# A change to a kernel

A Trainium2 kernel in Tile for eight cores. Each change is traced through the code before it is run; then its result is given, and at the end why.

## The inputs

From the reference program:

~~~python
D_MODEL = 1024
BATCH = 1
SEQ = 256
DEPTH = 2
GRID_W = 64
CTX_LEN = 256
CHUNK = 128
Q_BLOCK = 128
ROPE_THETA = 10000.0
EPS = 1e-6
A_GROUPS = 4
A_GROUP_DIM = 128
A_WIDTH = A_GROUPS * A_GROUP_DIM
B_HEADS = 4
B_KV_HEADS = 2
B_HEAD_DIM = 128
B_Q_WIDTH = B_HEADS * B_HEAD_DIM
B_KV_WIDTH = B_KV_HEADS * B_HEAD_DIM
AB_IN_WIDTH = 2 * A_WIDTH + B_Q_WIDTH + 2 * B_KV_WIDTH
AB_OUT_WIDTH = A_WIDTH + B_Q_WIDTH
C_HEADS = 8
C_Q_RANK = 384
C_KV_RANK = 256
C_NOPE = 128
C_ROPE = 64
C_V = 128
D_FF = 2816
N_EXPERTS = 8
TOP_K = 2
D_FF_EXPERT = 3584
kernel_name = 'hybrid_gmlp_gqa_mla_moe_diffusion_trunk'
~~~

The reference program's inputs, by name, type and shape, before any split over the cores:

~~~text
x: bfloat16 [1, 256, 1024]
c: bfloat16 [1, 1024]
ctx: bfloat16 [1, 256, 1024]
c_ctx: bfloat16 [1024]
ada_w: bfloat16 [2, 1024, 6144]
ada_b: bfloat16 [2, 6144]
g_pre_mix: bfloat16 [2, 1024]
g_post_mix: bfloat16 [2, 1024]
g_pre_ffn: bfloat16 [2, 1024]
g_post_ffn: bfloat16 [2, 1024]
ab_w_in: bfloat16 [1, 1024, 2048]
a_norm_g: bfloat16 [1, 512]
a_ws: bfloat16 [1, 4, 128, 128]
a_bs: bfloat16 [1, 4, 128]
b_qnorm_g: bfloat16 [1, 128]
b_knorm_g: bfloat16 [1, 128]
ab_w_out: bfloat16 [1, 1024, 1024]
ffn_w_in: bfloat16 [1, 1024, 5632]
ffn_w_out: bfloat16 [1, 2816, 1024]
mla_w_dq: bfloat16 [1, 1024, 384]
mla_qnorm_g: bfloat16 [1, 384]
mla_w_uq: bfloat16 [1, 384, 1536]
mla_w_dkv: bfloat16 [1, 1024, 320]
mla_kvnorm_g: bfloat16 [1, 256]
mla_w_ukv: bfloat16 [1, 256, 2048]
mla_w_o: bfloat16 [1, 1024, 1024]
moe_router: bfloat16 [1, 1024, 8]
moe_w_in: bfloat16 [1, 8, 1024, 7168]
moe_w_out: bfloat16 [1, 8, 3584, 1024]
~~~

## The kernel

This version passes the check below. Parts that the changes do not touch are left out, as marked.

~~~python
from contextlib import ExitStack
import ml_dtypes
import numpy as np
import concourse.bass as bass
import concourse.tile as tile
from concourse import mybir
ACT = mybir.ActivationFunctionType
ALU = mybir.AluOpType
AX = mybir.AxisListType
F16, BF, F32 = mybir.dt.float16, mybir.dt.bfloat16, mybir.dt.float32
G = [list(range(8))]
EPS = 1e-6
ALL8 = ("core_a", "core_b", "hbm")
def input_shard_spec():
    return {
        "ada_w": (None, None, ALL8),
        "ada_b": (None, ALL8),
        "ffn_w_out": (None, ALL8, None),
        "mla_w_uq": (None, None, ALL8),
        "mla_w_ukv": (None, None, ALL8),
        "moe_w_in": (None, "core_a", None, None),
        "moe_w_out": (None, "core_a", ("core_b", "hbm"), None),
    }
def _rope(rot_dim):
    row = np.repeat(np.arange(4, dtype=np.float32), 64)
    col = np.tile(np.arange(64, dtype=np.float32), 4)
    nf = rot_dim // 4
    inv = (np.float32(10000.0) ** (-np.arange(nf, dtype=np.float32) / np.float32(nf))).astype(np.float32)
    ang = np.stack([row[:, None] * inv, col[:, None] * inv], axis=1)
    ang = np.broadcast_to(ang[:, :, None, :], (256, 2, 2, nf)).reshape(256, rot_dim)
    return np.cos(ang).astype(np.float32), np.sin(ang).astype(np.float32)
def kernel(tc, ins, outs):
    nc = tc.nc
    V, S, P, T = nc.vector, nc.scalar, nc.gpsimd, nc.tensor
    dma = nc.sync.dma_start
    out = outs[0]
    consts = np.zeros((128, 512), np.float32)
    consts[:, 0:128] = np.eye(128)
    consts[:, 128:256] = np.triu(np.ones((128, 128)), 1)
    consts[:, 384:512] = 1.0
    cos_b, sin_b = _rope(128)
    sgn = np.ones((2, 2, 32), np.float32)
    sgn[:, 0] = -1
    rtab = np.concatenate([cos_b, sin_b * sgn.reshape(1, 128)], axis=1)
    cos_c, sin_c = _rope(64)
    pos = np.array([s * 128 + r * 16 + i for r in range(8) for s in range(2) for i in range(16)])
    ctab = np.tile(np.stack([cos_c[pos].T, sin_c[pos].T], axis=1), (2, 1, 1))
    c_dram = nc.inline_tensor(consts, name="c_consts")
    b_dram = nc.inline_tensor(np.eye(128, dtype=ml_dtypes.bfloat16), name="c_eye")
    r_dram = nc.inline_tensor(np.ascontiguousarray(rtab), name="c_rtab")
    m_dram = nc.inline_tensor(np.ascontiguousarray(ctab), name="c_ctab")
    i_dram = nc.inline_tensor(np.ascontiguousarray(np.broadcast_to(np.arange(1, 257, dtype=np.float32), (128, 256))), name="c_iota")
    e_dram = nc.inline_tensor(np.repeat(np.arange(8, dtype=np.float32).reshape(2, 4), 4, axis=0), name="c_mine")
    pid = nc.sync.partition_id()
    s_ = pid % 2
    o_ = 1 - s_
    g_ = pid // 2
    kv_ = pid // 4
    POOL_BYTES = 210 * 1000
    LNEXP, GELU, SILU = "natural_log_exp_and_others", "gelu_apprx_tanh_and_others", "silu_and_others"
    last_fn = [None]
    NOSYNC = mybir.DependencyInfo(mybir.DependencyClass.NoSync, mybir.DependencyReason.DATA)
    SYNC = mybir.DependencyInfo(mybir.DependencyClass.Sync, mybir.DependencyReason.DATA)
    def behind(x):
        if last_fn[0] is not None:
            tc.add_manual_dep(x.ins, last_fn[0], NOSYNC, reason="act order")
        last_fn[0] = x.ins.name
        return x
    def load_set(name):
        tc.keep_in_program_order(behind(S.preload_act_table_set(name)))
    def fn(*a, **k):
        return behind(S.activation(*a, **k))
    load_set(LNEXP)
    with (
        tc.sbuf_pool(name="big", bufs=1) as big,
        tc.sbuf_pool(name="tmp", bufs=1) as tmp,
        ExitStack() as late,
    ):
        early = ExitStack()
        psum = [early.enter_context(tc.psum_pool(name="ps", bufs=8))]
        live = []
        ph_ = [0]
        pending = []
        def phase(n):
            ph_[0] = n
        gate = [None]
        def go(dst, src):
            x = dma(out=dst, in_=src)
            if gate[0] is not None:
                tc.add_manual_dep(x.ins, gate[0], SYNC, reason="exchange first")
        def flush(n, after=None):
            gate[0] = after.ins.name if after is not None else None
            pending.sort(key=lambda x: x[0])
            while pending and pending[0][0] <= n:
                pending.pop(0)[1]()
        def later(n, dst, src):
            pending.append((n, lambda: go(dst, src)))
        def t_(shape, dt, name, a=None, e=None):
            a = ph_[0] if a is None else a
            e = a + 1 if e is None else e
            n = 1
            for d in shape[1:]:
                n *= d
            n = (n * (4 if dt == F32 else 2) + 63) // 64 * 64
            busy = sorted((o, m) for o, m, x, y in live if x <= e and a <= y)
            if e >= 9 and n <= 2048:
                off = POOL_BYTES // 64 * 64 - n
                for o, m in sorted(busy, key=lambda x: -x[0] - x[1]):
                    if o + m <= off:
                        break
                    off = min(off, o - n)
            else:
                off = 0
                for o, m in busy:
                    if o - off >= n:
                        break
                    off = max(off, o + m)
            assert off >= 0 and off + n <= POOL_BYTES, (name, off + n, a, e)
            live.append((off, n, a, e))
            return big.tile(shape, dt, name=name, offset=off)
        def bank(dt=F32, cols=None):
            return psum[-1].tile([128, cols or (512 if dt == F32 else 1024)], dt, name="bank", tag="b", bufs=8 if len(psum) == 1 else 2)
        def exch(dst, src, pat, stream, kind):
            with tc.collective(replica_groups=G, shared_outs=[dst[:]], sems=1, stream=stream) as cc:
                (r,) = cc.sems
                inc = cc.remote_dma_broadcast_einops(dst[:], src[:], remote_sem=r, **{kind: pat})
                cc.wait_inc(r, inc, acquire=[dst[:]])
        ada = [t_([128, 8, 768], BF, "ada0", 0, 1), t_([128, 8, 768], BF, "ada1", 0, 4)]
        xt = t_([128, 4, 1024], BF, "xt", 0, 0)
        xT = t_([128, 8, 512], BF, "xT", 0, 1)
        xn = t_([128, 8, 512], F32, "xn", 0, 1)
        hhi = t_([128, 8, 512], F16, "hhi", 0, 1)
        hlo = t_([128, 8, 512], BF, "hlo", 0, 1)
        wmix = t_([128, 8, 640], BF, "wmix", 0, 1)
        wout = t_([128, 8, 1024], BF, "wout", 0, 3)
        fwi = t_([128, 8, 2, 352], BF, "fwi", 0, 4)
        fwo = t_([128, 3, 1024], BF, "fwo", 0, 4)
        wdq = t_([128, 8, 384], BF, "wdq", 2, 6)
        wdkv = t_([128, 8, 320], BF, "wdkv", 2, 6)
        wo = t_([128, 8, 1024], BF, "wo", 5, 7)
        wuq = t_([128, 3, 192], BF, "wuq", 2, 6)
        wukv = t_([128, 2, 256], BF, "wukv", 2, 6)
        idb = t_([128, 128], BF, "idb", 0, 9)
        cc2 = t_([128, 2, 8], BF, "cc2")
        dma(out=cc2[:, 0, :], in_=ins["c"][0].rearrange("(p k) -> p k", k=8))
        dma(out=cc2[:, 1, :], in_=ins["c_ctx"].rearrange("(p k) -> p k", k=8))
        dma(out=idb[:], in_=b_dram[:, :])
        xl, xc = ins["x"][0], ins["ctx"][0]
        for n, (src, h) in enumerate(((xl, s_), (xc, s_), (xl, o_), (xc, o_))):
            dma(out=xt[:, n, :], in_=src[bass.ds(h * 128, 128), :])
        vecs = t_([128, 128], BF, "vecs", 0, 0)
        P.memset(vecs[:], 0.0)
        for n, nm in enumerate(("g_pre_mix", "g_post_mix", "g_pre_ffn", "g_post_ffn")):
            P.dma_start(out=vecs[16 * n:16 * n + 16, :], in_=ins[nm].rearrange("l (t p) -> (l t) p", p=128))
        P.dma_start(out=vecs[64:76, :], in_=ins["ada_b"].rearrange("l (t p) -> (l t) p", p=128))
        P.dma_start(out=vecs[76:79, :], in_=ins["mla_qnorm_g"].rearrange("l (t p) -> (l t) p", p=128))
        P.dma_start(out=vecs[79:81, :], in_=ins["mla_kvnorm_g"].rearrange("l (t p) -> (l t) p", p=128))
        ada_src = [ins["ada_w"][l].rearrange("(p k) n -> p k n", k=8) for l in range(2)]
        for q in range(4):
            dma(out=ada[0][:, 2 * q:2 * q + 2, :], in_=ada_src[0][:, 2 * q:2 * q + 2, :])
        wab = ins["ab_w_in"][0].rearrange("(k p) n -> p k n", p=128)
        for k4 in range(1):
            for n, off in enumerate((1024 + g_ * 128, 1536 + kv_ * 128, 1792 + kv_ * 128, 512 + g_ * 128, g_ * 128)):
                dma(out=wmix[:, k4 * 4:k4 * 4 + 4, n * 128:(n + 1) * 128], in_=wab[:, k4 * 4:k4 * 4 + 4, bass.ds(off, 128)])
        cst = t_([128, 512], F32, "cst", 0, 3)
        xo = t_([64, 1024], BF, "xo", 0, 1)
        rt = t_([128, 2, 256], F32, "rt", 0, 1)
        gb = t_([128, 3, 128], BF, "gb", 0, 2)
        wsr = t_([128, 128], BF, "wsr", 0, 1)
        bsr = t_([1, 128], BF, "bsr", 0, 2)
        ct = t_([128, 2, 256], F32, "ct", 0, 6)
        cto = t_([128, 2, 32], F32, "cto", 0, 6)
        rtr = t_([128, 8, 8], BF, "rtr", 0, 7)
        later(0, wdkv[:], ins["mla_w_dkv"][0].rearrange("(k p) n -> p k n", p=128))
        later(0, wdq[:], ins["mla_w_dq"][0].rearrange("(k p) n -> p k n", p=128))
        later(0, wuq[:], ins["mla_w_uq"][0].rearrange("(k p) n -> p k n", p=128))
        later(0, ct[:], m_dram[:, :, :])
        later(0, cto[:], m_dram[:, :, bass.ds(pid * 32, 32)])
        later(0, wukv[:], ins["mla_w_ukv"][0].rearrange("(k p) n -> p k n", p=128))
        wos = ins["mla_w_o"][0].rearrange("(k p) n -> p k n", p=128)
        wi0, wi1, wi2, wo2 = [], [], [], []
        fq = pid % 4
        for h in range(4):
            later(3.5, wo[:, 2 * h:2 * h + 2, :], wos[:, 2 * h:2 * h + 2, :])
        for (lst, n0, nf, ph_e, when) in (
            (wi0, 0, 256, 8.3, ((0, 2), (1, 3), (1, 3), (1, 3))),
            (wi1, 256, 256, 8.4, ((2, 4), (2, 4), (2, 4), (2, 4))),
            (wi2, 512, 384, 8.6, ((2, 4), (4, 6), (4, 6), (6, 8))),
        ):
            for e in range(4):
                w_, a_ = when[e]
                lst.append(t_([128, 8, 2, nf], BF, "wi%d_%d" % (n0, e), a_, ph_e))
                es = ins["moe_w_in"][0, e].rearrange("(k p) n -> p k n", p=128)
                for k4 in range(2):
                    for h in range(2):
                        later(w_, lst[e][:, k4 * 4:k4 * 4 + 4, h, :], es[:, k4 * 4:k4 * 4 + 4, bass.ds(fq * 896 + (h * 3584 + n0), nf)])
        for e in range(4):
            es = ins["moe_w_out"][0, e].rearrange("(f p) n -> p f n", p=128)
            parts = []
            for f0, f1 in ((0, 2), (2, 4), (4, 6), (6, 7)):
                early_ = e == 0 or (e == 1 and f0 < 4)
                parts.append(t_([128, f1 - f0, 1024], BF, "wob%d_%d" % (e, f0), 7 if early_ else 8.1, 8.9))
                later(5 if early_ else 6, parts[-1][:], es[:, f0:f1, :])
            wo2.append(parts)
        xe = [t_([128, 1024], BF, "xe%d" % k, 8.1, 8.6) for k in range(8)]
        hid2 = [t_([128, 1024], BF, "hid2_%d" % f, 8.25 if f < 2 else 8.35 if f < 4 else 8.5, 8.9) for f in range(7)]
        sgs = [t_([128, 1024], BF, "sg%d" % i, 8.25, 8.9) for i in range(2)]
        id32, ut = cst[:, 0:128], cst[:, 128:256]
        i256 = t_([128, 256], F32, "i256", 4, 6)
        later(3, i256[:], i_dram[:, :])
        iota = t_([128, 256], F16, "iota", 4, 9)
        mine = t_([128, 4], F32, "mine", 4, 8)
        later(3, mine[:], e_dram[bass.ds(pid, 1), :].rearrange("a b -> (a b)").partition_broadcast(128))
        idh = t_([128, 128], F16, "idh", 0, 9)
        onb = t_([128, 128], BF, "onb", 0, 9)
        utb = t_([128, 128], BF, "utb", 0, 9)
        P.memset(onb[:], 1.0)
        V.tensor_copy(idh[:], idb[:])
        zc = t_([128, 1], F32, "zc", 0, 9)
        P.memset(zc[:], 0.0)
        epst = t_([128, 1], F32, "epst", 0, 9)
        V.memset(epst[:], EPS)
        def bc(ap, n):
            return ap.unsqueeze(len(ap.shape)).to_broadcast(list(ap.shape) + [n])
        def bcm(ap, n):
            return ap.unsqueeze(1).to_broadcast([ap.shape[0], n] + list(ap.shape[1:]))
        def rstd_of(dst, src, n):
            fn(dst, src, ACT.Ln, bias=epst[0:dst.shape[0], :], scale=1.0 / n)
            fn(dst, dst, ACT.Exp, scale=-0.5)
        pss = bank()
        def ssq(k):
            T.matmul(pss[:], lhsT=onb[:], rhs=hlo[:, k, :], start=(k == 0), stop=(k == 7))
        for k in range(8):
            pt = bank(BF)
            for n in range(4):
                T.transpose(pt[:, n * 128:(n + 1) * 128], xt[:, n, k * 128:(k + 1) * 128], idb[:])
            S.activation(hlo[:, k, :], pt[:, 0:512], ACT.Square)
            V.tensor_copy(xT[:, k, :], pt[:, 0:512])
            if k > 3:
                ssq(k - 4)
        for k in range(4, 8):
            ssq(k)
        rb = t_([128, 512], F32, "rb")
        def rsqrt_dve(r, n, tag):
            I32 = mybir.dt.int32
            m, y = t_(list(r.shape), F32, "nm" + tag), t_(list(r.shape), F32, "ny" + tag)
            t = t_(list(r.shape), F32, "nt" + tag)
            V.tensor_scalar(m[:], r, 1.0 / n, EPS, ALU.mult, ALU.add)
            V.tensor_scalar(t[:].bitcast(I32), m[:].bitcast(I32), 1, None, ALU.logical_shift_right)
            V.tensor_scalar(y[:].bitcast(I32), t[:].bitcast(I32), -1.0, float(0x5f3759df), ALU.mult, ALU.add)
            for i in range(3):
                V.scalar_tensor_tensor(t[:], y[:], -0.5, y[:], ALU.mult, ALU.mult)
                V.tensor_tensor(t[:], t[:], m[:], ALU.mult)
                V.scalar_tensor_tensor(r if i == 2 else y[:], t[:], 1.5, y[:], ALU.add, ALU.mult)
        cf = t_([128, 2, 8], F32, "cf")
        ce = t_([128, 2, 8], F32, "ce")
        V.tensor_copy(cf[:], cc2[:])
        fn(ce[:], cf[:], ACT.Exp, scale=-1.0)
        V.tensor_scalar(ce[:], ce[:], 1.0, None, ALU.add)
        V.reciprocal(ce[:], ce[:])
        V.tensor_tensor(ce[:], cf[:], ce[:], ALU.mult)
        act = t_([128, 8, 4], F16, "act", 0, 5)
# ... lines 263 to 265 left out
        pv = bank(BF)
        T.transpose(pv[:, 0:128], vecs[:], idb[:])
        vT = t_([128, 128], F32, "vT", 0, 9)
        V.tensor_copy(vT[:], pv[:, 0:128])
        mall, A1, A2, GG1, GG2, mods = [], [], [], [], [], []
        def ada_stage(l):
# ... lines 272 to 278 left out
            bias = vT[:, 64 + 6 * l:70 + 6 * l]
            V.tensor_tensor(mm[:], pav[:, :, 0:2], bc(bias, 2), ALU.add)
            mm_last = V.tensor_tensor(mm[:], pav[:, :, 2:4], mm[:], ALU.add)
            mods.append(mm_last)
            ma = t_([128, 8, 12], F32, "mall%d" % l, e=5 + 4 * l)
            exch(ma, mm[:].rearrange("p i j -> p (i j)"), "R p f -> S p R f", "ada%d" % l, "repeat")
            mf = ma[:].rearrange("p r f -> p (r f)")
            comp = [mf[:, j * 16:(j + 1) * 16].rearrange("p (t c) -> p t c", c=2) for j in range(6)]
            gv = [vT[:, 16 * n + 8 * l:16 * n + 8 * l + 8] for n in range(4)]
            a1, a2 = t_([128, 8, 2], F32, "a1_%d" % l, e=5 + 4 * l), t_([128, 8, 2], F32, "a2_%d" % l, e=5 + 4 * l)
            g1, g2 = t_([128, 8, 2], F32, "g1_%d" % l, e=5 + 4 * l), t_([128, 8, 2], F32, "g2_%d" % l, e=5 + 4 * l)
            V.scalar_tensor_tensor(a1[:], comp[1], 1.0, bc(gv[0], 2), ALU.add, ALU.mult)
            P.tensor_tensor(g1[:], comp[2], bc(gv[1], 2), ALU.mult)
            V.scalar_tensor_tensor(a2[:], comp[4], 1.0, bc(gv[2], 2), ALU.add, ALU.mult)
            P.tensor_tensor(g2[:], comp[5], bc(gv[3], 2), ALU.mult)
            mall.append(comp)
            A1.append(a1)
            A2.append(a2)
            GG1.append(g1)
            GG2.append(g2)
        rstd_of(rb[:], pss[:], 1024)
        for k in range(8):
            eng = P if k in (2, 5, 7) else V
            eng.tensor_tensor(xn[:, k, :], xT[:, k, :], rb[:], ALU.mult)
        ada_stage(0)
        def g_dma(out, in_):
            x = dma(out=out, in_=in_)
            tc.add_manual_dep(x.ins, mods[0].ins.name, SYNC, reason="exchange first")
        wmix_off = (1024 + g_ * 128, 1536 + kv_ * 128, 1792 + kv_ * 128, 512 + g_ * 128, g_ * 128)
        for n, off in enumerate(wmix_off):
            g_dma(out=wmix[:, 4:8, n * 128:(n + 1) * 128], in_=wab[:, 4:8, bass.ds(off, 128)])
        g_dma(out=cst[:], in_=c_dram[:, :])
        for n in range(4):
            src = xl if n < 2 else xc
            g_dma(out=xo[16 * n:16 * n + 16, :], in_=src[bass.ds(pid * 16 + (n % 2) * 128, 16), :])
        g_dma(out=rt[:, 0, :], in_=r_dram[bass.ds(s_ * 128, 128), :])
        g_dma(out=rt[:, 1, :], in_=r_dram[bass.ds(o_ * 128, 128), :])
        g_dma(out=gb[:, 0, :], in_=ins["b_qnorm_g"][0].partition_broadcast(128))
        g_dma(out=gb[:, 1, :], in_=ins["b_knorm_g"][0].partition_broadcast(128))
        g_dma(out=gb[:, 2, :], in_=ins["a_norm_g"][0][bass.ds(g_ * 128, 128)].partition_broadcast(128))
        g_dma(out=wsr[:], in_=ins["a_ws"][0][bass.ds(g_, 1), :, :].rearrange("a i j -> (a i) j"))
        g_dma(out=bsr[:], in_=ins["a_bs"][0][bass.ds(g_, 1), :])
        wo_src = ins["ab_w_out"][0].rearrange("(k p) n -> p k n", p=128)
        for q in range(4):
            g_dma(out=wout[:, 2 * q:2 * q + 2, :], in_=wo_src[:, 2 * q:2 * q + 2, :])
        fsrc = ins["ffn_w_in"][0].rearrange("(k p) n -> p k n", p=128)
        for h in range(2):
            for q in range(2):
                g_dma(out=fwi[:, 4 * q:4 * q + 4, h, :], in_=fsrc[:, 4 * q:4 * q + 4, bass.ds(pid * 352 + h * 2816, 352)])
        g_dma(out=fwo[:, 0:2, :], in_=ins["ffn_w_out"][0][0:256, :].rearrange("(k p) n -> p k n", p=128))
        g_dma(out=fwo[0:96, 2, :], in_=ins["ffn_w_out"][0][256:352, :])
        for q in range(4):
            g_dma(out=ada[1][:, 2 * q:2 * q + 2, :], in_=ada_src[1][:, 2 * q:2 * q + 2, :])
        g_dma(out=rtr[:], in_=ins["moe_router"][0].rearrange("(k p) n -> p k n", p=128))
        phase(1)
        load_set(GELU)
        my = [bank(), bank()]
        oth = bank()
        pu = bank()
        for k in range(8):
            xk = xn[:, k, :].rearrange("p (a c t) -> p a c t", a=2, c=2)
            hk = hhi[:, k, :].rearrange("p (a c t) -> p a c t", a=2, c=2)
            for c in range(2):
                S.activation(hk[:, :, c, :], xk[:, :, c, :], ACT.Identity, bias=mall[0][0][:, k, c:c + 1], scale=A1[0][:, k, c:c + 1])
            for c in range(2):
                V.tensor_scalar(xk[:, :, c, :], xk[:, :, c, :], A1[0][:, k, c:c + 1], mall[0][0][:, k, c:c + 1], ALU.mult, ALU.add)
            (P if k in (0, 2, 3, 5, 6) else V).tensor_tensor(hlo[:, k, :], xn[:, k, :], hhi[:, k, :], ALU.subtract)
            st = (k == 0)
            for n in range(2):
                T.matmul(my[n][:], lhsT=hhi[:, k, n * 128:(n + 1) * 128], rhs=wmix[:, k, 0:512], start=st, stop=False, skip_group_check=True)
            for n in range(2):
                T.matmul(oth[:, n * 256:n * 256 + 256], lhsT=hhi[:, k, 256 + n * 128:384 + n * 128], rhs=wmix[:, k, 128:384], start=st and n == 0, stop=False, skip_group_check=True)
            T.matmul(pu[:, 0:256], lhsT=wmix[:, k, 512:640], rhs=hhi[:, k, 0:256], start=st, stop=(k == 7), skip_group_check=True)
            for kl in ([k - 1] if k == 7 else []) + [k - 1 if k < 7 else 7]:
                if kl < 0:
                    continue
                sp = (kl == 7)
                for n in range(2):
                    T.matmul(my[n][:, 0:256], lhsT=hlo[:, kl, n * 128:(n + 1) * 128], rhs=wmix[:, kl, 0:256], start=False, stop=sp, skip_group_check=True)
                T.matmul(my[0][:, 384:512], lhsT=hlo[:, kl, 0:128], rhs=wmix[:, kl, 384:512], start=False, stop=sp, skip_group_check=True)
                T.matmul(pu[:, 0:128], lhsT=wmix[:, kl, 512:640], rhs=hlo[:, kl, 0:128], start=False, stop=sp, skip_group_check=True)
                for n in range(2):
                    T.matmul(oth[:, n * 256:n * 256 + 128], lhsT=hlo[:, kl, 256 + n * 128:384 + n * 128], rhs=wmix[:, kl, 128:256], start=False, stop=sp, skip_group_check=True)
        CG = t_([128, 6, 128], F32, "CG", 1, 2)
        SG = t_([128, 3, 128], F32, "SG", 1, 2)
        for n, (ch, gi) in enumerate(((0, 0), (0, 1), (1, 1))):
            P.tensor_tensor(CG[:, n, :], rt[:, ch, 0:128], gb[:, gi, :], ALU.mult)
            for b in range(2):
                gs = gb[:, gi, :].rearrange("p (a b f) -> p a b f", a=2, b=2)
                ss = rt[:, ch, 128:256].rearrange("p (a b f) -> p a b f", a=2, b=2)
                sg = SG[:, n, :].rearrange("p (a b f) -> p a b f", a=2, b=2)
                P.tensor_tensor(sg[:, :, b, :], ss[:, :, b, :], gs[:, :, 1 - b, :], ALU.mult)
            P.tensor_copy(CG[:, 3 + n, :], gb[:, gi, :])
        pw = bank(BF)
        T.transpose(pw[:, 0:128], wsr[:], idb[:])
        wsT = t_([128, 128], BF, "wsT", 1, 2)
        V.tensor_copy(wsT[:], pw[:, 0:128])
        QK = t_([128, 6, 128], F32, "QK", e=2)
        V.tensor_copy(QK[:, 0:2, :], my[0][:, 0:256].rearrange("p (a f) -> p a f", f=128))
        S.copy(QK[:, 3:5, :], my[1][:, 0:256].rearrange("p (a f) -> p a f", f=128))
        othv = oth[:].rearrange("p (n f) -> p n f", f=256)
        V.tensor_copy(QK[:, 2:6:3, :], othv[:, :, 0:128])
        vt = t_([128, 4, 128], F16, "vt", e=2)
        S.copy(vt[:, 0, :], my[0][:, 256:384])
        S.copy(vt[:, 2, :], my[1][:, 256:384])
        V.tensor_copy(vt[:, 1:4:2, :], othv[:, :, 128:256])
        sqk = t_([128, 6, 128], F32, "sqk", 1, 2)
        rp = t_([128, 6, 128], F32, "rp", 1, 2)
        sv = t_([128, 2, 128], F32, "sv", 1, 2)
        rall = t_([128, 8], F32, "rall", 1, 2)
        for n, src in enumerate((my[0][:, 0:128], my[0][:, 128:256], oth[:, 0:128], my[1][:, 0:128], my[1][:, 128:256], oth[:, 256:384])):
            S.activation(sqk[:, n, :], src, ACT.Square, accum_out=rall[:, n:n + 1])
        gv = t_([128, 2, 128], F32, "gvv", 1, 2)
        for n in range(2):
            fn(gv[:, n, :], my[n][:, 384:512], ACT.Gelu_apprx_tanh)
        gu = t_([128, 256], F32, "guu", 1, 2)
        fn(gu[:], pu[:, 0:256], ACT.Gelu_apprx_tanh)
        load_set(LNEXP)
        po = bank(BF)
        for k in range(8):
            T.transpose(po[:, k * 64:(k + 1) * 64], xo[:, k * 128:(k + 1) * 128], idb[0:64, 0:64])
        xres = t_([128, 8, 64], F32, "xres", 0, 7)
        V.tensor_copy(xres[:].rearrange("p k t -> p (k t)"), po[:, 0:512])
        V.tensor_copy(utb[:], ut)
        phase(2)
        flush(0)
        V.tensor_tensor(sv[:], gv[:], gv[:], ALU.mult)
        V.tensor_reduce(rall[:, 6:8], sv[:], AX.X, ALU.add)
        rstd_of(rall[:], rall[:], 128)
        t2 = t_([128, 6, 2, 32], F32, "t2")
        xsw = QK[:, 0:3, :].rearrange("p n (a b f) -> p (n a) b f", a=2, b=2)
        sgv = SG[:].rearrange("p n (a b f) -> p (n a) b f", a=2, b=2)
        P.tensor_tensor(t2[:, :, 0, :], xsw[:, :, 1, :], sgv[:, :, 0, :], ALU.mult)
        P.tensor_tensor(t2[:, :, 1, :], xsw[:, :, 0, :], sgv[:, :, 1, :], ALU.mult)
        V.tensor_tensor(rp[:], QK[:], CG[:], ALU.mult)
        V.tensor_tensor(rp[:, 0:3, :], rp[:, 0:3, :], t2[:].rearrange("p (n a) b f -> p n (a b f)", a=2), ALU.add)
        dg = t_([128, 6, 128], F32, "dg")
        for n in range(6):
            V.tensor_scalar(dg[:, n, :], id32, rall[:, n:n + 1], None, ALU.mult)
        qT = t_([128, 2, 128], F32, "qT")
        kT = t_([128, 4, 128], F32, "kT")
        pq, pk = bank(), bank()
        for n, m in enumerate((0, 3)):
            T.matmul(pq[:, n * 128:(n + 1) * 128], lhsT=rp[:, m, :], rhs=dg[:, m, :], start=(n == 0), stop=True, skip_group_check=True)
        for n, m in enumerate((1, 2, 4, 5)):
            T.matmul(pk[:, n * 128:(n + 1) * 128], lhsT=rp[:, m, :], rhs=dg[:, m, :], start=(n == 0), stop=True, skip_group_check=True)
        V.tensor_copy(qT[:].rearrange("p a b -> p (a b)"), pq[:, 0:256])
        S.copy(kT[:, 0:2, :].rearrange("p a b -> p (a b)"), pk[:, 0:256])
        V.tensor_copy(kT[:, 2:4, :].rearrange("p a b -> p (a b)"), pk[:, 256:512])
        ao = t_([128, 8, 5, 16], F16, "ao")
        vgf = t_([128, 2, 128], F32, "vgf")
        vg = t_([128, 2, 128], F16, "vg")
        vgl = t_([128, 2, 128], F16, "vgl")
        pm = bank()
        for n in range(2):
            V.scalar_tensor_tensor(vgf[:, n, :], gv[:, n, :], rall[:, 6 + n:7 + n], gb[:, 2, :], ALU.mult, ALU.mult)
        P.tensor_copy(vg[:], vgf[:])
        P.tensor_tensor(vgl[:], vgf[:], vg[:], ALU.subtract)
        def softmax(pss, ns, scale, tag):
            out_, st_ = [], []
            for i, (ps, n) in enumerate(zip(pss, ns)):
                mx = t_([128, 1], F32, "mx%s%d" % (tag, i))
                sm = t_([128, 1], F32, "sm%s%d" % (tag, i))
                pf = t_([128, n], F32, "pf%s%d" % (tag, i), e=ph_[0])
                ph = t_([128, n], F16, "ph%s%d" % (tag, i), e=ph_[0])
                V.tensor_reduce(mx[:], ps, AX.X, ALU.max)
                V.tensor_scalar(mx[:], mx[:], -scale, None, ALU.mult)
                fn(pf[:], ps, ACT.Exp, bias=mx[:], scale=scale, accum_out=sm[:])
                out_.append(ph)
                st_.append((sm, pf))
            for ph, (sm, pf) in zip(out_, st_):
                V.reciprocal(sm[:], sm[:])
                V.tensor_scalar(ph[:], pf[:], sm[:], None, ALU.mult)
            return out_
        def pv_of(phs, ns, vts):
            dst, pTs = [], []
            for i, (ph, n) in enumerate(zip(phs, ns)):
                pt = bank(F16)
                for b in range(n // 128):
                    T.transpose(pt[:, b * 128:(b + 1) * 128], ph[:, b * 128:(b + 1) * 128], idh[:])
                pT = t_([128, 512], F16, "pT%d" % len(live), e=ph_[0])
                (S.copy if i else V.tensor_copy)(pT[:, 0:n], pt[:, 0:n])
                pTs.append(pT)
            pov = bank()
            for i, n in enumerate(ns):
                o = pov[:, i * 128:(i + 1) * 128]
                for b in range(n // 128):
                    T.matmul(o, lhsT=vts[i][b], rhs=pTs[i][:, b * 128:(b + 1) * 128], start=(i == 0 and b == 0), stop=(b == n // 128 - 1), skip_group_check=True)
                dst.append(o)
            return dst
        SC0 = 128.0 ** -0.5
# ... lines 470 to 479 left out
        for lc in range(2):
            V.tensor_tensor(ao[:, :, 1, :] if lc else gmf[:], gu[:, lc * 128:(lc + 1) * 128].rearrange("p (s i) -> p s i", i=16),
                            pm[:, lc * 128:(lc + 1) * 128].rearrange("p (s i) -> p s i", i=16), ALU.mult)
        P.tensor_copy(ao[:, :, 0, :], gmf[:])
# ... lines 484 to 490 left out
        def post(nt, nl, xr, gg, a2, b2, tag, last=False):
            tl = nt // nl
            def v16(ap):
                return ap.rearrange("p k (l t) -> p (k l) t", t=tl)
            def cv(ap):
                return bc(ap[:, :, 0:nl].rearrange("p k l -> p (k l)") if nl == 2 else ap[:, :, 0], tl)
# ... lines 497 to 501 left out
            if not last:
# ... lines 503 to 510 left out
                ps = bank()
                fn(xx[:], xr, ACT.Square)
                for k in range(8):
                    T.matmul(ps[:, 3 * nt:4 * nt], lhsT=onb[:], rhs=xx[:, k, :], start=(k == 0), stop=(k == 7), skip_group_check=True)
            lastx = [None]
            def half(h, py):
                ks = slice(h * 4, h * 4 + 4)
                yk = py.rearrange("p (k t) -> p k t", t=nt)
                S.activation(sq[:, ks, :], yk, ACT.Square)
                V.tensor_tensor(v16(y[:, ks, :]), v16(yk), cv(gg[:, ks, :]), ALU.mult)
                if not last:
                    P.tensor_tensor(xy[:, ks, 0, :], y[:, ks, :], y[:, ks, :], ALU.mult)
                    V.scalar_tensor_tensor(xy[:, ks, 1, :], y[:, ks, :], 2.0, xr[:, ks, :], ALU.mult, ALU.mult)
                    V.tensor_tensor(v16(ya[:, ks, :]), v16(y[:, ks, :]), cv(a2[:, ks, :]), ALU.mult)
            def sums():
                pr_ = bank() if last else ps
                for k in range(8):
                    T.matmul(pr_[:, 0:nt], lhsT=onb[:], rhs=sq[:, k, :], start=(last and k == 0), stop=(k == 7), skip_group_check=True)
                fn(ln[:], pr_[:, 0:nt], ACT.Ln, bias=epst[:], scale=1.0 / 1024)
                fn(r, ln[:], ACT.Exp, scale=-0.5)
                if last:
                    return y, r
                fn(r3[:, 0, :], ln[:], ACT.Exp, scale=-1.0)
                if not last:
                    for k in range(8):
                        T.matmul(ps[:, nt:3 * nt], lhsT=onb[:], rhs=xy[:, k, :, :], start=False, stop=(k == 7), skip_group_check=True)
                    V.tensor_tensor(w3[:], ps[:, nt:4 * nt].rearrange("p (c t) -> p c t", t=nt), r3[:], ALU.mult)
                    V.tensor_reduce(r2[:], w3[:].rearrange("p c t -> p t c"), AX.X, ALU.add)
                    clamp = V.tensor_scalar(r2[:], r2[:], 0.0, None, ALU.max)
                    rstd_of(r2[:], r2[:], 1024)
                for h in range(2):
                    ks = slice(h * 4, h * 4 + 4)
                    E = P if h else V
                    E.tensor_tensor(ya[:, ks, :], ya[:, ks, :], bcm(r, 4), ALU.mult)
                    x = E.tensor_tensor(ya[:, ks, :], ya[:, ks, :], xa[:, ks, :], ALU.add)
                    lastx[0] = x
                    if h == 0:
                        tc.add_manual_dep(x.ins, clamp.ins.name, NOSYNC, reason="sums first")
            def finish(h, dst, also=None):
                ks = slice(h * 4, h * 4 + 4)
                V.tensor_tensor(ya[:, ks, :], ya[:, ks, :], bcm(r2[:], 4), ALU.mult)
                V.tensor_tensor(v16(dst), v16(ya[:, ks, :]), cv(b2[:, ks, :]), ALU.add)
                if also is not None:
                    P.tensor_tensor(v16(also), v16(ya[:, ks, :]), cv(b2[:, ks, :]), ALU.add)
                if h:
                    x = P.tensor_tensor(y[:], y[:], bcm(r, 8), ALU.mult)
                    tc.add_manual_dep(x.ins, lastx[0].ins.name, NOSYNC, reason="later")
                    P.tensor_tensor(xr, xr, y[:], ALU.add)
            return half, sums, finish
        half, sums, finish = post(64, 2, xres[:], GG1[0], A2[0], mall[0][3], "p0")
# ... lines 561 to 578 left out
        for h in range(2):
# ... lines 580 to 582 left out
            exch(fall[h], fT[h][:].rearrange("p k t -> p (k t)"), "R p f -> S p R f", "ag2%d" % h, "repeat")
        load_set(SILU)
        phase(4)
        ada_stage(1)
# ... lines 587 to 590 left out
        def lat(ap):
            return ap.rearrange("p (r t) -> p r t", t=64)[:, :, 0:32]
# ... lines 593 to 602 left out
        def swiglu(dst, g, u, n, w):
            e = t_([128, 512], F32, "sge%d" % len(live), 4, 5)
            fn(e[0:n, 0:w], g, ACT.Silu)
            V.tensor_tensor(dst, e[0:n, 0:w], u, ALU.mult)
        for m in range(3):
# ... lines 608 to 612 left out
        yr = [t_([128, 8, 384], F16, "yr%d" % h, 4, 6) for h in range(2)]
        load_set(LNEXP)
        for dt in range(8):
            pb = bank()
# ... lines 617 to 659 left out
        def mm(dst, lhsT, rhs, stop):
            T.matmul(dst, lhsT=lhsT, rhs=rhs, start=first[0], stop=stop, skip_group_check=True)
            first[0] = False
# ... lines 663 to 677 left out
        sc = t_([128, 224], BF, "sc")
        S.activation(sc[:], pc[:, 0:224], ACT.Square)
        pn = bank()
        for j in range(2):
# ... lines 682 to 684 left out
        rn = t_([128, 96], F32, "rn")
        rstd_of(rn[:, 0:64], pn[:, 0:64], 256)
        rstd_of(rn[:, 64:96], pn[:, 64:96], 384)
        kvf = t_([128, 224], F32, "kvf")
        kvs = t_([128, 512], F16, "kvs")
# ... lines 690 to 700 left out
        V.tensor_copy(krf[:, 32:64], pr[:, 32:64])
        P.tensor_tensor(krf[:, 0:32], ka[:, 0, :], ka[:, 1, :], ALU.add)
        P.tensor_copy(krh[:], krf[:])
        P.tensor_copy(kvs[0:64, 224:288], krh[0:64, :])
# ... lines 705 to 740 left out
        qrl = t_([64, 256], F16, "qrl")
        P.tensor_tensor(qrf[:], qr[:, 0, :], qr[:, 1, :], ALU.add)
        P.tensor_copy(qrh[:], qrf[:])
        P.tensor_tensor(qrl[:], qrf[0:64, :], qrh[0:64, :], ALU.subtract)
# ... lines 745 to 799 left out
        V.tensor_tensor(ex[:, :, 0:1], m8[:, :, 1:2], m8[:, :, 0:1], ALU.subtract)
        fn(ex[:, :, 0:1], ex[:, :, 0:1], ACT.Exp)
        V.tensor_scalar(ex[:, :, 1:2], ex[:, :, 0:1], 1.0, None, ALU.add)
        V.reciprocal(ex[:, :, 1:2], ex[:, :, 1:2])
        V.tensor_copy(ft[:, :, 1026:1027], ex[:, :, 1:2])
        V.tensor_tensor(ft[:, :, 1027:1028], ex[:, :, 0:1], ex[:, :, 1:2], ALU.mult)
        for s in range(2):
            for kh in range(2):
# ... lines 808 to 810 left out
                (S.copy if kh else V.tensor_copy)(ft[:, s, kh * 512:kh * 512 + 512], ptk[0:16, 0:512])
        load_set(SILU)
        early.close()
        psum.append(late.enter_context(tc.psum_pool(name="ps2", bufs=1)))
        wide = [psum[-1].tile([128, 1024], F32, name="wide%d" % i) for i in range(3)]
# ... lines 816 to 821 left out
        def e4(ap):
            return ap.rearrange("p (e n) -> p e n", n=256)
# ... lines 824 to 829 left out
        M = t_([128, 2, 4], BF, "M")
        V.tensor_tensor(M[:], oh[:, :, 0, :], oh[:, :, 1, :], ALU.add)
        M2 = t_([128, 4], BF, "M2")
        V.tensor_tensor(M2[:], M[:, 0, :], M[:, 1, :], ALU.add)
        ppos = bank()
        T.matmul(ppos[:, 8:12], lhsT=onb[:], rhs=M2[:], start=True, stop=True, skip_group_check=True)
        T.matmul(ppos[:, 4:8], lhsT=onb[:], rhs=M[:, 0, :], start=False, stop=False, skip_group_check=True)
        T.matmul(ppos[:, 0:8], lhsT=utb[:], rhs=M[:].rearrange("p a b -> p (a b)"), start=False, stop=True, skip_group_check=True)
        tabi = t_([1, 8], mybir.dt.int32, "tabi", e=9)
        V.tensor_scalar(tabi[:, 0:4], ppos[0:1, 8:12], 1.0, 256.0, ALU.max, ALU.min)
        V.tensor_reduce(tabi[:, 4:5], ppos[0:1, 8:12], AX.X, ALU.max)
        pos = t_([128, 2, 4], F32, "pos")
        V.scalar_tensor_tensor(pos[:], ppos[:, 0:8].rearrange("p (s e) -> p s e", e=4), 1.0, M[:], ALU.add, ALU.mult)
        Pm = [t_([128, 4, 256], BF, "Pm%d" % i, e=8.2) for i in range(2)]
        for s in range(2):
            for e in range(4):
                (P if s and e > 1 else V).tensor_scalar(Pm[s][:, e, :], iota[:], pos[:, s, e:e + 1], None, ALU.is_equal)
        _, cnts = nc.values_load_multi_w_load_instructions(
            tabi[0:1, 0:4], engines=[T.engine, V.engine], min_val=1, max_val=256,
            skip_runtime_bounds_check_because="the min and max that write the table clamp it")
        shp = [T.shape_register(e) for e in range(4)]
        vshp = [V.shape_register(e) for e in range(4)]
# ... lines 852 to 855 left out
        gt = t_([128, 2, 4], F32, "gt")
        P.tensor_tensor(gt[:], gsel[:, :, 0, :], gsel[:, :, 1, :], ALU.add)
        def dyn(ps, e, w, rhs, start, stop):
            T.matmul(ps[0:w.shape[1], e * 256:(e + 1) * 256].shape_from_register(shp[e]), lhsT=w,
                     rhs=rhs[:, e * 256:(e + 1) * 256].shape_from_register(shp[e]),
                     start=start and e % 2 == 0, stop=stop, skip_group_check=True)
        def wide_tile():
            turn[0] += 1
            return wide[turn[0] % 3]
# ... lines 865 to 878 left out
        def flip(chunk, dst):
            pgt = bank(F16)
            for e in range(4):
                for s in range(2):
                    T.transpose(pgt[:, e * 256 + s * 128:e * 256 + s * 128 + 128], Pg[s][:, e, chunk * 128:(chunk + 1) * 128], idh[:])
            V.tensor_copy(dst[:].rearrange("p q t -> p (q t)"), pgt[:])
        def win(ws, h, f):
            ps = wide_tile()
            for k in range(8):
                for e in range(4):
                    dyn(ps, e, ws[e][:, k, h, f * 128:(f + 1) * 128], xe[k], k == 0, k == 7)
            return ps
        for f in range(7):
# ... lines 892 to 899 left out
            pg_ = win(ws, 0, fl)
            fn(sgs[f % 2][:], pg_[:], ACT.Silu)
            pu_ = win(ws, 1, fl)
            V.tensor_tensor(hid2[f][:], sgs[f % 2][:], pu_[:], ALU.mult)
        flip(0, PgT)
        load_set(LNEXP)
        phase(8.7)
        ms = t_([128, 8, 256], F16, "ms", 8.7, 9)
        ya = t_([128, 8, 4, 256], F16, "ya", 8.7, 9)
        yT = [t_([128, 512], F16, "yT%d" % i, 8.7, 9) for i in range(2)]
        def turned(dt, chunk):
            pty = bank(F16)
            for e in range(4):
                T.transpose(pty[:, e * 128:(e + 1) * 128], ya[:, dt, e, chunk * 128:(chunk + 1) * 128], idh[:])
            V.tensor_copy(yT[dt % 2][:], pty[:, 0:512])
        def combine(dt, chunk, PT):
            pcb = bank()
            for e in range(4):
                T.matmul(pcb[:, 0:256], lhsT=yT[dt % 2][:, e * 128:(e + 1) * 128], rhs=PT[:, e, :].rearrange("p (s r i) -> p r s i", s=2, i=16),
                         start=(e == 0), stop=(e == 3))
            dst = ms[:, :, dt * 32:(dt + 1) * 32]
            src = pcb[:, 0:256].rearrange("p (s t) -> p s t", t=32)
            if chunk:
                V.tensor_tensor(dst, src, dst, ALU.add)
            else:
                V.tensor_copy(dst, src)
# ... lines 926 to 957 left out
        for s in range(2):
            V.tensor_tensor(xb[:, s, :, :], xl_[:, :, s * 16:(s + 1) * 16], y[:, :, s * 16:(s + 1) * 16], ALU.add)
            ptk = bank(BF)
            T.transpose(ptk[:, 0:128], xb[:, s, :, :].rearrange("p k i -> p (k i)"), idb[:])
            V.tensor_copy(ot[:, s, :], ptk[:, 0:128])
            with tc.collective(replica_groups=G, shared_outs=[og[s][:]], sems=1, stream="ag5%d" % s) as cc:
                (rs,) = cc.sems
                inc = cc.remote_dma_broadcast_einops(og[s][:], ot[:, s, :], remote_sem=rs, repeat="R (k i) j -> S (R i) k j", sizes={"i": 16})
                cc.wait_inc(rs, inc, acquire=[og[s][:]])
            dma(out=out[0][s * 128:(s + 1) * 128, :].rearrange("p (k j) -> p k j", j=128), in_=og[s][:])
~~~

## The check

Each version is built for the chip and then run in the instruction-level simulator with its race detector on. The run must end, and the outputs must be finite and agree with the reference within bounds. A version can fail by a data race, a semaphore race, a deadlock, NaN or inf, wrong values, a read of memory that it has not written, or a refusal by the build. The simulator fills memory that was never written with NaN and refuses most reads of bytes that still belong to an earlier tile. Tile gives a tile its slot at its first write; tiles of one tag take their slots in the order in which the code first writes them, while other ready work may be reordered; a deadlock over slots is found when the kernel is built. The race detector takes semaphore waits and drains, with what follows from them, as order. Queue order serves between TensorE's matmuls and transposes, except in the row-tile case below; on another engine it does not order a compute instruction's write after an earlier compute instruction's read, whatever the distance. It also counts as data races, when nothing orders them, two engines on one PSUM bank and 32-partition quadrant, reads included; two matmuls from different row tiles of one tiling mode into one bank and quadrant; and two Pool instructions in which different Q7 cores both read or both write the same 16 partitions, the cores being counted from each operand's start partition. A wait on an engine's compute instruction covers its earlier compute instructions. Most reads of SBUF or PSUM bytes last written under another tensor's name are refused, padding included.

## Change 1, to the kernel above

~~~diff
--- before.py
+++ after.py
@@ -34,10 +34,7 @@
     V, S, P, T = nc.vector, nc.scalar, nc.gpsimd, nc.tensor
     dma = nc.sync.dma_start
     out = outs[0]
-    consts = np.zeros((128, 512), np.float32)
-    consts[:, 0:128] = np.eye(128)
-    consts[:, 128:256] = np.triu(np.ones((128, 128)), 1)
-    consts[:, 384:512] = 1.0
+    consts = np.eye(128, dtype=np.float32)
     cos_b, sin_b = _rope(128)
     sgn = np.ones((2, 2, 32), np.float32)
     sgn[:, 0] = -1
@@ -46,7 +43,7 @@
     pos = np.array([s * 128 + r * 16 + i for r in range(8) for s in range(2) for i in range(16)])
     ctab = np.tile(np.stack([cos_c[pos].T, sin_c[pos].T], axis=1), (2, 1, 1))
     c_dram = nc.inline_tensor(consts, name="c_consts")
-    b_dram = nc.inline_tensor(np.eye(128, dtype=ml_dtypes.bfloat16), name="c_eye")
+    b_dram = nc.inline_tensor(np.concatenate([np.eye(128), np.triu(np.ones((128, 128)), 1)], axis=1).astype(ml_dtypes.bfloat16), name="c_eye")
     r_dram = nc.inline_tensor(np.ascontiguousarray(rtab), name="c_rtab")
     m_dram = nc.inline_tensor(np.ascontiguousarray(ctab), name="c_ctab")
     i_dram = nc.inline_tensor(np.ascontiguousarray(np.broadcast_to(np.arange(1, 257, dtype=np.float32), (128, 256))), name="c_iota")
@@ -57,7 +54,7 @@
     g_ = pid // 2
     kv_ = pid // 4
     POOL_BYTES = 210 * 1000
-    LNEXP, GELU, SILU = "natural_log_exp_and_others", "gelu_apprx_tanh_and_others", "silu_and_others"
+    LNEXP, SILU = "natural_log_exp_and_others", "silu_and_others"
     last_fn = [None]
     NOSYNC = mybir.DependencyInfo(mybir.DependencyClass.NoSync, mybir.DependencyReason.DATA)
     SYNC = mybir.DependencyInfo(mybir.DependencyClass.Sync, mybir.DependencyReason.DATA)
@@ -144,7 +141,7 @@
         cc2 = t_([128, 2, 8], BF, "cc2")
         dma(out=cc2[:, 0, :], in_=ins["c"][0].rearrange("(p k) -> p k", k=8))
         dma(out=cc2[:, 1, :], in_=ins["c_ctx"].rearrange("(p k) -> p k", k=8))
-        dma(out=idb[:], in_=b_dram[:, :])
+        dma(out=idb[:], in_=b_dram[:, 0:128])
         xl, xc = ins["x"][0], ins["ctx"][0]
         for n, (src, h) in enumerate(((xl, s_), (xc, s_), (xl, o_), (xc, o_))):
             dma(out=xt[:, n, :], in_=src[bass.ds(h * 128, 128), :])
@@ -162,7 +159,7 @@
         for k4 in range(1):
             for n, off in enumerate((1024 + g_ * 128, 1536 + kv_ * 128, 1792 + kv_ * 128, 512 + g_ * 128, g_ * 128)):
                 dma(out=wmix[:, k4 * 4:k4 * 4 + 4, n * 128:(n + 1) * 128], in_=wab[:, k4 * 4:k4 * 4 + 4, bass.ds(off, 128)])
-        cst = t_([128, 512], F32, "cst", 0, 3)
+        cst = t_([128, 128], F32, "cst", 0, 3)
         xo = t_([64, 1024], BF, "xo", 0, 1)
         rt = t_([128, 2, 256], F32, "rt", 0, 1)
         gb = t_([128, 3, 128], BF, "gb", 0, 2)
@@ -205,15 +202,16 @@
         xe = [t_([128, 1024], BF, "xe%d" % k, 8.1, 8.6) for k in range(8)]
         hid2 = [t_([128, 1024], BF, "hid2_%d" % f, 8.25 if f < 2 else 8.35 if f < 4 else 8.5, 8.9) for f in range(7)]
         sgs = [t_([128, 1024], BF, "sg%d" % i, 8.25, 8.9) for i in range(2)]
-        id32, ut = cst[:, 0:128], cst[:, 128:256]
+        id32 = cst[:, 0:128]
         i256 = t_([128, 256], F32, "i256", 4, 6)
+        utb = t_([128, 128], BF, "utb", 0, 9)
+        later(3, utb[:], b_dram[:, 128:256])
         later(3, i256[:], i_dram[:, :])
         iota = t_([128, 256], F16, "iota", 4, 9)
         mine = t_([128, 4], F32, "mine", 4, 8)
         later(3, mine[:], e_dram[bass.ds(pid, 1), :].rearrange("a b -> (a b)").partition_broadcast(128))
         idh = t_([128, 128], F16, "idh", 0, 9)
         onb = t_([128, 128], BF, "onb", 0, 9)
-        utb = t_([128, 128], BF, "utb", 0, 9)
         P.memset(onb[:], 1.0)
         V.tensor_copy(idh[:], idb[:])
         zc = t_([128, 1], F32, "zc", 0, 9)
@@ -331,7 +329,6 @@
             g_dma(out=ada[1][:, 2 * q:2 * q + 2, :], in_=ada_src[1][:, 2 * q:2 * q + 2, :])
         g_dma(out=rtr[:], in_=ins["moe_router"][0].rearrange("(k p) n -> p k n", p=128))
         phase(1)
-        load_set(GELU)
         my = [bank(), bank()]
         oth = bank()
         pu = bank()
@@ -388,23 +385,32 @@
         rall = t_([128, 8], F32, "rall", 1, 2)
         for n, src in enumerate((my[0][:, 0:128], my[0][:, 128:256], oth[:, 0:128], my[1][:, 0:128], my[1][:, 128:256], oth[:, 256:384])):
             S.activation(sqk[:, n, :], src, ACT.Square, accum_out=rall[:, n:n + 1])
-        gv = t_([128, 2, 128], F32, "gvv", 1, 2)
+        gx = t_([128, 512], F32, "gx", 1, 2)
+        ge = t_([128, 512], F32, "ge", 1, 2)
+        gvu = t_([128, 512], F32, "gvu", 1, 2)
+        gv = gvu[:, 0:256].rearrange("p (n f) -> p n f", f=128)
+        gu = gvu[:, 256:512]
         for n in range(2):
-            fn(gv[:, n, :], my[n][:, 384:512], ACT.Gelu_apprx_tanh)
-        gu = t_([128, 256], F32, "guu", 1, 2)
-        fn(gu[:], pu[:, 0:256], ACT.Gelu_apprx_tanh)
-        load_set(LNEXP)
+            V.tensor_copy(gx[:, n * 128:(n + 1) * 128], my[n][:, 384:512])
+        V.tensor_copy(gx[:, 256:512], pu[:, 0:256])
+        P.tensor_tensor(ge[:], gx[:], gx[:], ALU.mult)
+        P.tensor_scalar(ge[:], ge[:], 0.044715, 1.0, ALU.mult, ALU.add)
+        P.tensor_tensor(ge[:], ge[:], gx[:], ALU.mult)
+        V.tensor_scalar(ge[:], ge[:], -50.0, None, ALU.max)
+        def gelu_end():
+            fn(ge[:], ge[:], ACT.Exp, scale=-2.0 * (2.0 / np.pi) ** 0.5)
+            P.tensor_scalar(ge[:], ge[:], 1.0, None, ALU.add)
+            V.reciprocal(ge[:], ge[:])
+            P.tensor_tensor(gvu[:], gx[:], ge[:], ALU.mult)
         po = bank(BF)
         for k in range(8):
             T.transpose(po[:, k * 64:(k + 1) * 64], xo[:, k * 128:(k + 1) * 128], idb[0:64, 0:64])
         xres = t_([128, 8, 64], F32, "xres", 0, 7)
         V.tensor_copy(xres[:].rearrange("p k t -> p (k t)"), po[:, 0:512])
-        V.tensor_copy(utb[:], ut)
         phase(2)
         flush(0)
-        V.tensor_tensor(sv[:], gv[:], gv[:], ALU.mult)
-        V.tensor_reduce(rall[:, 6:8], sv[:], AX.X, ALU.add)
-        rstd_of(rall[:], rall[:], 128)
+        rstd_of(rall[:, 0:6], rall[:, 0:6], 128)
+        gelu_end()
         t2 = t_([128, 6, 2, 32], F32, "t2")
         xsw = QK[:, 0:3, :].rearrange("p n (a b f) -> p (n a) b f", a=2, b=2)
         sgv = SG[:].rearrange("p n (a b f) -> p (n a) b f", a=2, b=2)
@@ -430,6 +436,9 @@
         vg = t_([128, 2, 128], F16, "vg")
         vgl = t_([128, 2, 128], F16, "vgl")
         pm = bank()
+        for n in range(2):
+            fn(sv[:, n, :], gv[:, n, :], ACT.Square, accum_out=rall[:, 6 + n:7 + n])
+        rstd_of(rall[:, 6:8], rall[:, 6:8], 128)
         for n in range(2):
             V.scalar_tensor_tensor(vgf[:, n, :], gv[:, n, :], rall[:, 6 + n:7 + n], gb[:, 2, :], ALU.mult, ALU.mult)
         P.tensor_copy(vg[:], vgf[:])
~~~

### Trace

1. Hunks in order.
- `consts` becomes a [128,128] fp32 eye; `b_dram` becomes [128,256] bf16, eye beside the strict upper triangle.
- The name `GELU` goes.
- `idb` loads `b_dram[:, 0:128]`.
- `cst` shrinks from [128,512] to [128,128] fp32.
- `ut` goes. `utb` is declared earlier and filled by `later(3, utb[:], b_dram[:, 128:256])`.
- `load_set(GELU)` goes.
- `gv` and `gu` become views of `gvu`. New tiles are `gx`, `ge`, `gvu` ([128,512] fp32, phases 1 to 2). Gelu is spelled out over Vector, Pool and Scalar. `load_set(LNEXP)` and `V.tensor_copy(utb[:], ut)` go.
- `rstd_of` on `rall` splits into columns 0:6 and 6:8, with `gelu_end()` between.
- The squares of `gv` move to Scalar with `accum_out` into `rall[:, 6+n]`.

2. Constants. `g_dma(out=cst[:], in_=c_dram[:, :])` now moves 128x128 into 128x128. `id32 = cst[:, 0:128]` covers the tile, and `dg` multiplies by it as before. Column 384 onwards has no printed reader. The triangle keeps its formula `np.triu(np.ones((128, 128)), 1)`; 0 and 1 are exact in bf16. Values match.

3. Does anything read `utb` before it is written? The printed reader is `T.matmul(ppos[:, 0:8], lhsT=utb[:], ...)`, after the second PSUM pool opens. The writer is queued at 3 beside `i256` and `mine`. `flush` pops all entries with key at most n, and the expert weights queued at 5 and 6 sort behind it. The calling flush lines are left out, but the queue is shared with loads needed earlier or equally early. `flush(0)` leaves it pending; any flush at 3 or more issues it, and its program position precedes the routing matmul as it does for the other key-3 loads. Tile then supplies the DMA wait. Source and destination are both bf16, so the sync queue needs no cast.

4. Space, since offsets move. `cst` drops from 2048 to 512 bytes, so with `vecs` ending at 118080 it ends at 118592, and `rtr` ends at 126400 rather than 127936. Running first fit onward:
- `wi0` occupies 29824 to 62592 and `wi1` 62592 to 95360.
- `wi2_0` goes to 126400..138688, `wi2_1` to 95360..107648, `wi2_2` to 107648..119936, `wi2_3` to 0..12288.
- `wob0_0` still fits at 119936..124032, before `rtr` at 126272.
- `wob2_6` needs 2048 and fits in 124032..126400.
- The `wob` series ends at 173504, `xe` at 189888, the first two `hid2` at 193984, `sgs` at 198080.

Each late high edge is 1536 below its former place, under the limit of 210000. The small tiles at the top total the same; only their order changes.

5. Phase 1 to 2 space. The new tiles take 6144 bytes against the former 2048, growth of 4096 less 1536. Phase 1 holds roughly 145 KB: the early tiles reach about 126 KB, and the mixer temporaries add about 20 KB. No overflow follows.

6. Gelu values. `ge = x*x`, then `0.044715*x^2 + 1`, then times x, giving `x + 0.044715x^3`. The exponent scale is `-2*(2/pi)^0.5 = -1.5958`. The end result is `x / (1 + exp(-1.5958 * ge))`, the tanh form since `0.5(1+tanh z) = 1/(1+exp(-2z))`. Trip values: x=0 gives 0; x=1 gives ge 1.0447, exp 0.1888, result 0.841.

7. Can the exponential overflow? `ALU.max` with -50 caps the argument at 79.8, about 4.5e34, which is finite in fp32. The reciprocal is near 2e-35, still normal. A large positive x underflows to 0 and yields x. No NaN arises.

8. Engine legality. Pool touches only `gx`, `ge` and `gvu`, all SBUF; the Trainium skill's PSUM page bars GpSimd from PSUM, and `V.tensor_copy(gx..., my[n]...)` and the `pu` copy take the data out on Vector. Each Vector copy has one PSUM input. Pool operands all start at partition 0, so each Q7 core keeps its own 16 partitions. All in-place updates are ordered by Tile.

9. Are the views written before reads? `gx` columns 0:128, 128:256, 256:512 cover 512. `gvu[:]` is written whole in `gelu_end()`, called before `vgf`, the squares and the `gu` product. `gv[:, n, :]` maps to columns n*128, and `gu` to 256:512; the order matches `gx`. `gu[:, lc * 128:...]` on a view indexes the same way.

10. `rall`. Columns 0:6 come from the six `accum_out` squares and are normalised alone; 6:8 are now written by the two new squares before `rstd_of(rall[:, 6:8], ...)`. For n=0 and 1 the columns are 6 and 7. No column is read unwritten, and the six used by `dg` are not normalised twice.

11. Could the Scalar chain close a cycle? `behind` orders fn calls: Ln, Exp on 0:6, Exp of `ge`, the two Squares, Ln, Exp on 6:8, then the rest. The Squares wait on Pool and Vector work fed only by `ge` and `gx`, which need `my` and `pu`. These are done before `pq` and `pk`. The chain never waits on a later fn. PSUM tile count is unchanged, and `my` and `pu` are released by Vector copies and sqk squares, none waiting on a later bank. The order of first writes stands.

12. Tables. With `load_set(GELU)` gone the active set stays LNEXP until `load_set(SILU)`. Exp and Ln are in it; the Trainium skill's ScalarE page says cheap functions such as identity and copy fill every set, and that the compiler back end loads before any activation needing one. Square already runs under LNEXP on `hlo`. No removed load leaves a function without a table.

13. PSUM readers. Vector copies and Scalar squares share the `my` banks; Tile serialises two engines within one bank, so no collision follows. The banks have other Scalar and Vector readers already, such as `QK` and `vt`, under the same tracking.

14. Weighing. The change looks closed in values, space and order. The riskiest new access is the `utb` load replacing the on-chip copy; the `later(3, utb[:], ...)` entry, queued with `i256` and `mine` ahead of the routing matmul, closes it. The remaining doubt is the left-out lines that may use `cst` or sit tight in phase 7. The forecast is a pass.

Verdict before the run: it passes the check (chance of passing: 87 in 100).

### Result

The version passed the check.

## Why change 1 passed

A near version produced NaN or inf:

~~~text
concourse.bass_interp.WorkerFailure: Worker process crashed during simulation: 1 (exit code 1), 2 (exit code 1), 3 (exit code 1), 4 (exit code 1), 5 (exit code 1), 6 (exit code 1), 7 (exit code 1), 8 (exit code 1)
Worker 1 raised bass_rust.NonfiniteError: dt.float32@ge_572_set:[[512, 128], [1, 512]]_acted has 22 nonfinite elements, 0.0335693359375%
(The other workers' errors are in this exception's `raised`, and on stderr.)
~~~

From that version to this one:

~~~diff
--- before.py
+++ after.py
@@ -397,4 +397,5 @@
         P.tensor_scalar(ge[:], ge[:], 0.044715, 1.0, ALU.mult, ALU.add)
         P.tensor_tensor(ge[:], ge[:], gx[:], ALU.mult)
+        V.tensor_scalar(ge[:], ge[:], -50.0, None, ALU.max)
         def gelu_end():
             fn(ge[:], ge[:], ACT.Exp, scale=-2.0 * (2.0 / np.pi) ** 0.5)
~~~

The place where this could most easily have broken is the open-coded gelu, whose exponential can overflow for large negative inputs. The line `V.tensor_scalar(ge[:], ge[:], -50.0, None, ALU.max)` keeps it right.

`gelu_end()` runs `fn(ge[:], ge[:], ACT.Exp, scale=-2.0 * (2.0 / np.pi) ** 0.5)`. The scale is about -1.5958, and fp32 overflows above about exp(88.7), so `ge` below about -55.6 gives inf. As `ge` is x + 0.044715x^3, that means x below about -10.1. With the floor at -50 the exponent stops at about 79.8 and the exponential at about 4.5e34; the reciprocal, about 2.2e-35, is still normal.

The near version differs only by that Vector line. Its message names `ge`, a 128 by 512 tile ending in `acted`, with 22 nonfinite elements: 22 of 65536 is the printed 0.0336 percent. Some inputs of the test do reach the range.

The nonfinite check in the message decides that case. Arithmetically the reciprocal of inf would likely be 0 and the product near 0, the right limit; this was not run. The floor costs nothing that matters: at x near -10 the factor 2.2e-35 leaves a result of practically 0.

The other new access, `utb` by DMA, is written under its own name before `lhsT=utb[:]`.

On a chip. No chip run of this version is shown, and a pass in the simulator leaves that open.

The trace in hindsight. Step 7 decided it: the cap of 79.8 and about 4.5e34 recount correctly, and the near run shows that inputs in this range occur, which the trace did not establish. Step 14 names the `utb` load as the riskiest access, whereas the near run shows the `ge` floor doing necessary work.

The offsets in step 4 recount: `cst` ends at 118592, `rtr` at 126400, the `wob` series at 173504, `sgs` at 198080. Step 3 rested on left-out `flush` calls and step 5 on rough sums. The pass settles that `utb` arrives before its use, that the left-out lines do not need the dropped part of `cst`, and that the tiles fit.

To carry over. When a table function is replaced by an open-coded form containing an exponential, find the input at which fp32 overflows and check for a clamp before it: an intermediate inf fails the check even if the final result would be finite.
